# A change to a kernel

A Trainium2 kernel in Tile. Each change is traced through the code before it is run; then its result is given, and at the end why.

## The inputs

From the reference program:

~~~python
D_MODEL = 1024
BATCH = 1
SEQ = 256
DEPTH = 1
HEAD_DIM = 64
HEADS_DIFF = 4
HEADS_MOBA = 8
N_HEADS_TOTAL = HEADS_DIFF + HEADS_MOBA
DIFF_WIDTH = HEADS_DIFF * 2 * HEAD_DIM
MOBA_WIDTH = HEADS_MOBA * HEAD_DIM
MIX_WIDTH = DIFF_WIDTH + MOBA_WIDTH
IN_PROJ_WIDTH = 3 * MIX_WIDTH
DIFF_Q_BLOCK = 128
MOBA_BLOCK = 256
MOBA_TOPK = 3
MOBA_Q_CHUNK = 16
NUM_BUCKETS = 32
MAX_DISTANCE = 2048
N_GROUPS = 4
EXPERTS_PER_GROUP = 8
N_EXPERTS = N_GROUPS * EXPERTS_PER_GROUP
EXPERTS_PER_TOKEN = 2
EXPERT_HIDDEN = 256
DISPATCH_CHUNK = 256
RMS_EPS = 1e-6
NEG_INF = -1e30
DEPTH_2 = 2
N_MIXERS = 2
NORM_EPS = 1e-6
D_RNN = 128 * round(4 * D_MODEL / (3 * 128))
LRU_BLOCKS = 16
LRU_BLOCK = D_RNN // LRU_BLOCKS
LRU_C = 8.0
CONV_WIDTH = 4
FOX_HEADS = 16
FOX_HEAD_DIM = D_MODEL // FOX_HEADS
QUERY_BLOCK = 128
PEER_HEADS = 8
PEER_KEYS = 128
PEER_EXPERTS = PEER_KEYS * PEER_KEYS
PEER_TOPK = 16
PEER_QDIM = 256
PEER_HALF = PEER_QDIM // 2
TOKEN_CHUNK = 128
def setup_inputs(seed=0):
    out = dict(first_inputs(seed))
    for name, value in second_inputs(seed + 1).items():
        if name != "x":
            out[name + "_2"] = value
    return out
def setup_inputs(seed=0):
    import zlib
    import numpy as np
    out = dict(_drawn_inputs(seed))
    spreads = {}
    factors = {'lambda_q1': 8.0,
     'moba_q_g': 3.332,
     'moba_k_g': 3.183,
     'l0_mix_norm_g_2': 2.948,
     'l0_lru_conv_b_2': 3.394,
     'l0_lru_ra_b_2': 8.0,
     'l0_lru_ri_b_2': 8.0,
     'l0_ffn_norm_g_2': 4.503,
     'l0_ffn_mod_b_2': 5.556,
     'l1_mix_norm_g_2': 8.0,
     'l1_mix_mod_b_2': 8.0,
     'l1_fox_f_b_2': 2.713,
     'l1_fox_q_norm_g_2': 8.0,
     'l1_fox_k_norm_g_2': 8.0,
     'l1_ffn_norm_g_2': 4.882,
     'l1_ffn_mod_b_2': 6.735}
    for name, (base, spread) in spreads.items():
        noise = np.random.default_rng([zlib.crc32(name.encode()), seed]).standard_normal(out[name].shape)
        drawn = base * np.exp(spread * noise) if base else spread * noise
        out[name] = __import__('jax').numpy.asarray(drawn.astype(out[name].dtype))
    for name, factor in factors.items():
        out[name] = (out[name] * factor).astype(out[name].dtype)
    return out
~~~

## The kernel

This version passes the check below. Parts that the changes do not touch are left out, as marked.

~~~python
import math
from contextlib import ExitStack
import concourse.bass as bass
import concourse.tile as tile
from concourse import mybir
F32 = mybir.dt.float32
F32R = mybir.dt.float32r
BF16 = mybir.dt.bfloat16
I32 = mybir.dt.int32
U32 = mybir.dt.uint32
AF = mybir.ActivationFunctionType
ALU = mybir.AluOpType
AX = mybir.AxisListType
PSUM = bass.MemoryType.PSUM
DRAM = bass.MemoryType.DRAM
P = 128
T = 256
D = 1024
EPS = 1e-6
NEG = -1e30
def view(x, offset, ap):
    return bass.AP(tensor=x.tensor, offset=x.offset + offset, ap=ap)
# ... lines 23 to 29 left out
class Kern:
    def __init__(self, ctx, tc, io):
        self.ctx, self.tc, self.nc, self.io = ctx, tc, tc.nc, io
        nc = self.nc
        self.cp = ctx.enter_context(tc.tile_pool(name="cp", bufs=1))
        self.sp = ctx.enter_context(tc.tile_pool(name="sp", bufs=2))
        self.pt = ctx.enter_context(tc.tile_pool(name="pt", bufs=2, space=PSUM))
# ... lines 37 to 41 left out
    def consts(self):
# ... lines 43 to 46 left out
        self.ident = cp.tile([P, P], F32, name="ident")
        nc.vector.tensor_scalar(self.ident, jp, 0.0, None, op0=ALU.is_equal)
# ... lines 49 to 57 left out
    def pool(self, ctx, name, bufs=1, **kw):
        return ctx.enter_context(self.tc.tile_pool(name=name, bufs=bufs, reuse_waits="tile", **kw))
    def stream(self, ctx, slots):
        self.wp = self.pool(ctx, "wp", slots)
        self.hp = self.pool(ctx, "hp")
    def raw(self, n=2048):
        return self.wp.tile([P, 2048], F32, tag="w", name="w")[:, :n]
    def load(self, src, n=2048):
        v = self.raw(n)[:src.shape[0]]
        if len(src.shape) == 3:
            v = v[:, :src.shape[1] * src.shape[2]].rearrange("p (a b) -> p a b", a=src.shape[1])
        self.nc.sync.dma_start(v, src)
        return v
# ... lines 71 to 79 left out
        for _ in self.rsqrt_steps(*a):
# ... lines 81 to 104 left out
    def norm_T(self, scale, bias=None, parts=True, h=None, ws=None):
        nc, sp = self.nc, self.sp
        ss = sp.tile([P, 2], F32, tag="n_ss", name="n_ss")
        junk = self.raw().bitcast(BF16)[:, :2 * D].rearrange("p (a b) -> p a b", a=2)
        nc.scalar.activation(junk[:, 0], self.x[0], AF.Square, accum_out=ss[:, 0:1])
        nc.vector.scalar_tensor_tensor(junk[:, 1], self.x[1], 1.0, self.x[1], op0=ALU.mult, op1=ALU.mult,
                                       accum_out=ss[:, 1:2])
        if ws is not None:
            ws.first(2)
        rs = sp.tile([P, 2], F32, tag="n_rs", name="n_rs")
        self.rsqrt(rs, ss, 1.0 / D, EPS)
        xpt = self.raw().rearrange("p (a b c) -> p a b c", a=2, b=8)
        xp = [xpt[:, t] for t in range(2)]
        nc.scalar.activation(xp[0], self.x[0].rearrange("t (p k) -> t k p", k=8), AF.Copy, scale=rs[:, 0:1])
        nc.vector.tensor_scalar(xp[1], self.x[1].rearrange("t (p k) -> t k p", k=8), rs[:, 1:2], None, op0=ALU.mult)
        if h is None:
            h = self.raw().rearrange("p (a b) -> p a b", a=8)
        hi = lo = None
        if parts:
            hi = self.hp.tile([P, 8, T], F32R, tag="hi", name="hi")
            lo = self.hp.tile([P, 8, T], F32R, tag="lo", name="lo")
        def part(k2):
            self.split(hi[:, 2 * k2:2 * k2 + 2], lo[:, 2 * k2:2 * k2 + 2], h[:, 2 * k2:2 * k2 + 2])
        for k2 in range(4):
            ps = self.pt.tile([P, 2, 2, P], F32, tag="tr", name="n_tr")
            for kk in range(2):
                for t in range(2):
                    nc.tensor.transpose(ps[:, kk, t, :], xp[t][:, 2 * k2 + kk, :], self.ident)
            for kk in range(2):
                k = 2 * k2 + kk
                o = h[:, k, :].rearrange("p (a b) -> p a b", a=2)
                if k2 % 2 == 0:
                    b = 0.0 if bias is None else bias[:, k:k + 1]
                    nc.scalar.activation(o, ps[:, kk], AF.Identity, bias=b, scale=scale[:, k:k + 1])
                elif bias is None:
                    nc.vector.tensor_scalar(o, ps[:, kk], scale[:, k:k + 1], None, op0=ALU.mult)
                else:
                    nc.vector.tensor_scalar(o, ps[:, kk], scale[:, k:k + 1], bias[:, k:k + 1],
                                            op0=ALU.mult, op1=ALU.add)
            if parts and k2:
                part(k2 - 1)
            if ws is not None and k2 % 2 == 0:
                ws.low()
        if parts:
            part(3)
        return h, hi, lo, xp
# ... lines 151 to 154 left out
class Stream:
    def __init__(self, K, srcs, ahead=3, raw=3, count=None):
        self.K, self.srcs, self.ahead, self.done, self.out = K, srcs, ahead, 0, {}
        self.raw, self.loaded, self.count = raw, [], count or 2 * len(srcs)
    def load(self, upto):
        while len(self.loaded) < min(upto, len(self.srcs)):
            src = self.srcs[len(self.loaded)]
            self.loaded.append(src(self.K) if callable(src) else self.K.load(src, 2048))
# ... lines 163 to 187 left out
    def low(self):
        if self.lows:
            j = self.done - len(self.lows)
            hi, lo = self.out[j]
# ... lines 192 to 195 left out
def attend(K, aw, S, units):
    nc = K.nc
    def unit(halves, t, diff, finish):
# ... lines 199 to 221 left out
        rc = aw.tile([P, 2], F32, tag="rc", name="rc")
        nc.vector.reciprocal(rc, sm)
        if diff is not None:
            c1 = aw.tile([P, 1], F32, tag="c1", name="c1")
            nc.vector.tensor_mul(c1, rc[:, 1:2], diff)
            nc.vector.tensor_scalar(Pr[:, 1, :nk], Pr[:, 1, :nk], c1, None, op0=ALU.mult)
            nc.vector.scalar_tensor_tensor(Pr[:, 0, :nk], Pr[:, 0, :nk], rc[:, 0:1], Pr[:, 1, :nk], op0=ALU.mult, op1=ALU.add)
        else:
            nc.scalar.activation(Pr[:, 0, :nk], Pr[:, 0, :nk], AF.Copy, scale=rc[:, 0:1])
# ... lines 231 to 233 left out
        tr = K.pt.tile([P, 2, 2, P], F32, tag="tr", name="ptr")
        for r in range(nr):
            for j in range(t + 1):
                nc.tensor.transpose(tr[:, r, j, :], Pr[:, r, j * P:(j + 1) * P], K.ident)
        yield
        PT = aw.tile([P, 2, 2, P], F32, tag="PT", name="PT", bufs=2)
        nc.scalar.activation(PT[:, :nr, :t + 1], tr[:, :nr, :t + 1], AF.Copy)
        yield
        yield from finish(PT)
    todo, live = list(units), []
# ... lines 244 to 252 left out
def steps(g, n=1):
    for _ in range(n):
        next(g, None)
def project(K, acc, ws, y, n):
    for i in range(n):
        w = ws.get(i)
# ... lines 259 to 262 left out
def finish_rows(go, done, pr, s0, s1):
# ... lines 264 to 271 left out
    for _ in pr:
        pass
def residual(K, acc, gate):
    nc = K.nc
    for t in range(2):
        for h in range(2):
            xs = K.x[t][:, h * 512:(h + 1) * 512]
            if gate is None:
                nc.vector.tensor_add(xs, acc[t][h], xs)
            else:
                g = K.raw(512)
                nc.vector.tensor_mul(g, acc[t][h], gate[:, h * 512:(h + 1) * 512])
                (nc.gpsimd if t else nc.vector).tensor_tensor(out=xs, in0=g, in1=xs, op=ALU.add)
# ... lines 285 to 291 stand in the diff
        order = ((0, "qd", 0), (1, "kd", 1), (2, "vd", None), (3, "qm", 2), (4, "km", 3), (5, "vm", None))
        ws = Stream(K, [view(w_in, c * 512 + 4 * k4 * W, [[8 * W, P], [W, 4], [1, 512]]) for c, _, _ in order for k4 in range(2)])
        g1 = K.col(io["norm1_g"], "g1")
        ws.load(2)
        rb = ap_.tile([32, 12], F32, name="rb")
        nc.gpsimd.dma_start(rb, io["rel_bias"])
        gq = ap_.tile([P, 4], F32, name="gq")
        for i, n in enumerate(("diff_q_g", "diff_k_g", "moba_q_g", "moba_k_g")):
            for r in range(2):
                nc.gpsimd.dma_start(gq[64 * r:64 * r + 64, i:i + 1], view(io[n], 0, [[1, 64], [1, 1]]))
        gsub = ap_.tile([P, 1], F32, name="gsub")
        nc.gpsimd.dma_start(gsub, view(io["diff_sub_g"], 0, [[1, P], [1, 1]]))
# ... lines 304 to 316 left out
        _, hi, lo, _ = K.norm_T(g1, ws=ws)
# ... lines 318 to 320 left out
        def tables():
            nc.vector.tensor_scalar(anti, ja, 0.0, None, op0=ALU.is_equal)
            ptb = K.pt.tile([P, 512], F32, tag="tr", name="ptb")
# ... lines 324 to 334 left out
            pg = K.pt.tile([P, 512], F32, tag="tr", name="pg")
# ... lines 336 to 341 left out
            lp = tmp[:1, 896:1024].rearrange("p (a b) -> p a b", a=2)
            nc.vector.tensor_mul(lp, lr[:, 0:2, :], lr[:, 2:4, :])
            ls = ap_.tile([1, 2], F32, name="ls")
            nc.vector.reduce_sum(ls, lp, axis=AX.X)
# ... lines 346 to 348 left out
            nc.vector.tensor_scalar(lam1, lam1, -(0.8 - 0.6), None, op0=ALU.add)
            yield
            plam = K.pt.tile([P, 512], F32, tag="tr", name="plam")
            nc.tensor.matmul(plam[:, 0:1], K.ones[0:1, :], lam1, start=True, stop=True)
            nc.vector.tensor_copy(nlam, plam[:, 0:1])
            tb0 = [K.raw(1536).rearrange("p (a b) -> p a b", a=6) for _ in range(2)]
            for i in range(2):
                nc.sync.dma_start(tb0[i], view(gd, 6 * i * 383, [[1, P], [383, 6], [1, 256]]))
            yield
            yield
            for j in range(6):
                pf = K.pt.tile([P, 512], F32, tag="tr", name="pf")
                nc.tensor.matmul(pf, anti, tb0[j // 3][:, 2 * (j % 3):2 * (j % 3) + 2, :], start=True, stop=True)
                nc.scalar.activation(tb.rearrange("p a b -> p (a b)")[:, 512 * j:512 * j + 512], pf, AF.Copy)
# ... lines 363 to 366 left out
        def post(ps, name, gi, pool):
            if gi is None:
                nc.scalar.activation(vv[name][0], ps[0], AF.Copy)
                nc.vector.tensor_copy(vv[name][1], ps[1])
                return
            ssn = aw.tile([P, 2, 8], F32, tag="ssn", name="ssn")
            sqs = []
            for t in range(2):
                sq = aw.tile([P, 8, 64], F32, tag="sq", name="sq")
                nc.scalar.activation(sq, ps[t], AF.Square)
                sqs.append(sq)
            yield
            for t in range(2):
                nc.vector.reduce_sum(ssn[:, t, :], sqs[t], axis=AX.X)
            rr = aw.tile([P, 16], F32, tag="rr", name="rr")
            yield
# ... lines 383 to 389 stand in the diff
            yield
            for t in range(2):
                tr = pool.tile([P, 4, P], F32, tag="acc", name="qtr")
                for i in range(4):
                    nc.tensor.transpose(tr[:, i, :], res[t][:, 2 * i:2 * i + 2, :], K.ident)
                o = qk[name][:, :, t * P:(t + 1) * P]
                if t == 0:
                    nc.scalar.activation(o, tr, AF.Copy, scale=gq[:, gi:gi + 1])
                    yield
                else:
                    nc.vector.tensor_scalar(o, tr, gq[:, gi:gi + 1], None, op0=ALU.mult)
        def chunk(i, pool, hook):
            ps = [pool.tile([P, 512], F32, tag="acc", name="acc") for _ in range(2)]
            for j in range(4):
                w = ws.get(4 * i + j)
                for t in range(2):
                    for k in range(2):
                        kk = 2 * j + k
                        K.mm3(ps[t], (hi[:, kk, t * P:(t + 1) * P], lo[:, kk, t * P:(t + 1) * P]),
# ... lines 409 to 412 left out
        with ExitStack() as c1:
# ... lines 414 to 419 left out
            for i in range(3):
                nxt = chunk(i, acc, early)
                for g in (pend,):
                    for _ in g:
# ... lines 424 to 426 left out
        for g in (pend, tabs):
            for _ in g:
# ... lines 429 to 431 left out
        mixT = lambda c, q: (mhi[:, c, q], (mlo if c < 4 else hi)[:, c, q])
        yd = {}
        def diff_done(c, t):
            def f(PT):
                o = K.pt.tile([P, P], F32, tag="tr", name="do")
# ... lines 437 to 439 left out
                if c == 0:
                    yd[t] = aw.tile([P, 4, P], F32, tag="yd", name="yd")
                nc.scalar.activation(yd[t][:, c, :], o, AF.Copy)
# ... lines 443 to 445 left out
                sq = aw.tile([P, 4, P], F32, tag="sq", name="sqd")
                nc.scalar.activation(sq, yd[t], AF.Square)
                yield
                s4 = aw.tile([P, 4], F32, tag="s4", name="s4")
                nc.vector.reduce_sum(s4, sq, axis=AX.X)
                r4 = aw.tile([P, 4], F32, tag="r4", name="r4")
# ... lines 452 to 456 left out
                tr = K.pt.tile([P, 4, P], F32, tag="tr", name="dtr")
                for i in range(4):
                    nc.tensor.transpose(tr[:, i, :], yn[:, i, :], K.ident)
                yield
                q = slice(t * P, (t + 1) * P)
                nc.scalar.activation(mhi[:, 0:4, q], tr, AF.Copy, scale=gsub)
                nc.vector.scalar_tensor_tensor(mlo[:, :, q], tr, gsub, mhi[:, 0:4, q].bitcast(F32), op0=ALU.mult, op1=ALU.subtract)
            return f
        def moba_done(c, t):
            def f(PT):
                o = K.pt.tile([P, P], F32, tag="tr", name="mo")
# ... lines 468 to 485 left out
        att = attend(K, aw, [ps2.tile([P, 256], F32, name=f"S{r}") for r in range(2)], units)
# ... lines 487 to 490 left out
        with ExitStack() as c2:
# ... lines 492 to 498 left out
            for i in range(3, 6):
                nxt = chunk(i, accB, late)
                for _ in pend:
# ... lines 502 to 504 left out
            for _ in pend:
                pass
            wo = Stream(K, [view(w_out, 2 * j * P * D, [[D, P], [P * D, 2], [1, D]]) for j in range(4)], ahead=2)
            wo.load(2)
        while done[0] < 26:
            go(1)
        ps3 = K.pool(ctx, "ps3", space=PSUM)
        acc = [[ps3.tile([P, 512], F32, tag=f"op{t}{h}", name="op") for h in range(2)] for t in range(2)]
        finish_rows(go, done, project(K, acc, wo, mixT, 8), 28, 34)
        residual(K, acc, None)
CAP = 32
# ... lines 516 to 522 stand in the diff
        g2 = K.col(io["norm2_g"], "g2")
        rg = mp.tile([P, 8, 4], F32, name="rg")
        nc.scalar.dma_start(rg, view(io["router_group"], 0, [[32, P], [4, 8], [1, 4]]))
        re = mp.tile([P, 4, 8, 8], F32, name="re")
        nc.scalar.dma_start(re, view(io["router_expert"], 0, [[64, P], [8 * D, 4], [8, 8], [1, 8]]))
        iot = mp.tile([P, 256], F32, name="iot")
        nc.gpsimd.iota(iot, pattern=[[1, 256]], base=0, channel_multiplier=0, allow_small_or_imprecise_dtypes=True)
        slotp = mp.tile([P, 8], F32, name="slotp")
        nc.gpsimd.iota(slotp, pattern=[[P, 8]], base=0, channel_multiplier=1, allow_small_or_imprecise_dtypes=True)
        md = mod_steps(K, ctx, "l0_mix", [pm.tile([P, 512], F32, tag="gu", name="md") for i in range(2)], 8)
        steps(md, 3)
        h = mp.tile([P, 8, T], F32, name="h")
        _, _, _, xp = K.norm_T(g2, parts=False, h=h)
        steps(md, 2)
# ... lines 537 to 543 stand in the diff
        for t in range(2):
            (nc.scalar.copy if t else nc.vector.tensor_copy)(xs_[:, t], xp[t])
        pl = pm.tile([P, 512], F32, tag="sm", name="pl", bufs=1)
        for k in range(8):
            nc.tensor.matmul(pl[:36, :T], rw[:, k, :], h[:, k, :], start=k == 0, stop=k == 7)
        LT = K.raw(T)[:36]
        nc.scalar.activation(LT, pl[:36, :T], AF.Copy)
        pl = K.pt.tile([P, 2, 36], F32, tag="tr", name="plT")
        for t in range(2):
            nc.tensor.transpose(pl[:, t, :], LT[:, t * P:(t + 1) * P], K.ident[:36, :36])
# ... lines 554 to 556 left out
        gm = mp.tile([P, 2, 8], F32, name="gm")
        gi = mp.tile([P, 2, 8], U32, name="gi")
# ... lines 559 to 561 left out
        ex = mp.tile([P, 2, 4], F32, name="ex")
        nc.vector.tensor_sub(ex, L[:, :, 0:4], gm[:, :, 0:1].to_broadcast([P, 2, 4]))
        nc.scalar.activation(ex, ex, AF.Exp)
        pg = mp.tile([P, 2], F32, name="pg")
        nc.vector.reduce_sum(pg, ex, axis=AX.X)
        nc.vector.reciprocal(pg, pg)
        gf = mp.tile([P, 2], F32, name="gf")
        nc.vector.tensor_copy(gf, gi[:, :, 0])
        pen = mp.tile([P, 2, 4], F32, name="pen")
# ... lines 571 to 573 left out
        ME = mp.tile([P, 2, 32], F32, name="ME")
        nc.vector.tensor_tensor(out=ME.rearrange("p t (g e) -> p t g e", g=4), in0=L[:, :, 4:].rearrange("p t (g e) -> p t g e", g=4),
                                in1=pen[:, :, :, None].to_broadcast([P, 2, 4, 8]), op=ALU.add)
        ev = mp.tile([P, 2, 8], F32, name="ev")
        ei = mp.tile([P, 2, 8], U32, name="ei")
# ... lines 579 to 581 left out
        ef = mp.tile([P, 2, 2], F32, name="ef")
        nc.vector.tensor_copy(ef, ei[:, :, 0:2])
        wt = mp.tile([P, 2, 2], F32, name="wt")
        e1 = mp.tile([P, 2], F32, name="e1")
        nc.vector.tensor_sub(e1, ev[:, :, 1], ev[:, :, 0])
        nc.scalar.activation(e1, e1, AF.Exp)
        den = mp.tile([P, 2], F32, name="den")
        nc.vector.tensor_scalar(den, e1, 1.0, None, op0=ALU.add)
        nc.vector.reciprocal(den, den)
        nc.vector.tensor_mul(wt[:, :, 0], den, pg)
        nc.vector.tensor_mul(wt[:, :, 1], wt[:, :, 0], e1)
        oh = mp.tile([P, 2, 2, 32], F32, name="oh")
        for t in range(2):
            for c in range(2):
                nc.vector.tensor_scalar(oh[:, t, c, :], iot[:, 0:32], ef[:, t, c:c + 1], None, op0=ALU.is_equal)
        M = mp.tile([P, 2, 32], F32, name="M")
        nc.vector.tensor_add(M, oh[:, :, 0, :], oh[:, :, 1, :])
        pp = pm.tile([P, 2, 32], F32, tag="sm", name="pp", bufs=1)
# ... lines 600 to 602 left out
        pq = mp.tile([P, 2, 2, 32], F32, name="pq")
        nc.vector.tensor_tensor(out=pq, in0=oh, in1=pp[:, :, None, :].to_broadcast([P, 2, 2, 32]), op=ALU.mult)
        pos = mp.tile([P, 2, 2], F32, name="pos")
        nc.vector.reduce_sum(pos, pq, axis=AX.X)
        over = mp.tile([P, 2, 2], F32, name="over")
        nc.vector.tensor_scalar(over, pos, float(CAP), None, op0=ALU.is_ge)
        slot = mp.tile([P, 2, 2], F32, name="slot")
        nc.vector.scalar_tensor_tensor(slot, ef, float(CAP), pos, op0=ALU.mult, op1=ALU.add)
        nc.vector.scalar_tensor_tensor(slot, over, 1e6, slot, op0=ALU.mult, op1=ALU.add)
# ... lines 612 to 615 left out
        nov = mp.tile([1, 1], I32, name="nov")
# ... lines 617 to 629 left out
        def gather_part(g, o, k):
            if k == 0:
                XG[g] = mp.tile([P, 2, 8, P], F32, name=f"XG{g}", tag="XG", bufs=3)
            ps = pm.tile([P, 2, 256], F32, tag="y", name="gx")
            for kk in range(2):
                for t in range(2):
                    nc.tensor.matmul(ps[:, kk, :], xs_[:, t, k + kk, :], o[:, t, :], start=t == 0, stop=t == 1)
            for kk in range(2):
                dst, src, gain = XG[g][:, :, k + kk, :], ps[:, kk, :].rearrange("p (a b) -> p a b", a=2), g2[:, k + kk:k + kk + 1]
                if k % 4:
                    nc.scalar.activation(dst, src, AF.Copy, scale=gain)
# ... lines 641 to 645 left out
        SW = mp.tile([P, 2, 2, T], F32, name="SW")
        for i, src in enumerate((slot, wt)):
            ps = K.pt.tile([P, 2, 2, P], F32, tag="tr", name="swp")
            for c in range(2):
                for t in range(2):
                    nc.tensor.transpose(ps[:, c, t, :], src[:, t, c:c + 1].to_broadcast([P, P]), K.ident)
            nc.scalar.activation(SW[:, i].rearrange("p c (a b) -> p c a b", a=2), ps, AF.Copy)
        YS, CW = {}, {}
        def expert_in(i):
            W = {}
            for n in ("w_gate", "w_up", "w_down"):
                for r in range(4):
                    e = (4 * i + r) * D * 256
                    W[n, r] = K.load(view(io[n], e, [[2048, P], [D, 2], [1, D]] if n == "w_down" else [[2048, P], [256, 8], [1, 256]]), 2048)
            x = XG[i // 2][:, i % 2]
            gu = pm.tile([P, 512], F32, tag="gu", name="gu")
            for j, n in enumerate(("w_gate", "w_up")):
                for k in range(8):
                    for r in range(4):
                        s = r * CAP
                        nc.tensor.matmul(gu[s:s + CAP, j * 256:j * 256 + 256], x[:, k, s:s + CAP], W[n, r][:, k, :],
                                         start=k == 0, stop=k == 7, tile_position=(0, s))
            sl = mw.tile([P, 256], F32, tag="sl", name="sl")
            nc.scalar.activation(sl, gu[:, 0:256], AF.Silu)
            hid = mw.tile([P, 2, P], F32, tag="hid", name="hid")
            nc.vector.tensor_mul(hid, sl.rearrange("s (p k) -> s k p", k=2), gu[:, 256:].rearrange("s (p k) -> s k p", k=2))
            f = mw.tile([P, 2, T], F32, tag="cwf", name="cwf")
            CW[i] = mw.tile([P, T], F32, tag="cw", name="cw", bufs=4)
            nc.vector.scalar_tensor_tensor(f, SW[:, 0], slotp[:, i:i + 1], SW[:, 1], op0=ALU.is_equal, op1=ALU.mult)
            nc.vector.tensor_add(CW[i], f[:, 0, :], f[:, 1, :])
            return W, hid
        def expert_out(i, W, hid):
            ps = K.pt.tile([P, 2, P], F32, tag="tr", name="htr")
            for k in range(2):
                nc.tensor.transpose(ps[:, k, :], hid[:, k, :], K.ident)
            hT = mw.tile([P, 2, P], F32, tag="hidT", name="hidT")
            nc.scalar.activation(hT, ps, AF.Copy)
            YS[i] = XG[i // 2][:, i % 2].rearrange("p a b -> p (a b)")
            for h_ in range(2):
                y = pm.tile([P, 512], F32, tag="y", name="y")
                for k in range(2):
                    for r in range(4):
                        s = r * CAP
                        nc.tensor.matmul(y[s:s + CAP, :], hT[:, k, s:s + CAP], W["w_down", r][:, k, h_ * 512:h_ * 512 + 512],
                                         start=k == 0, stop=k == 1, tile_position=(0, s))
                if h_:
                    nc.scalar.activation(YS[i][:, 512:], y, AF.Copy)
                else:
                    nc.vector.tensor_copy(YS[i][:, :512], y)
        def combine(i):
            for t in range(2):
                for h_ in range(2):
                    ps = pm.tile([P, 512], F32, tag="sm" if h_ else "cb", name="cb", bufs=1)
# ... lines 699 to 704 stand in the diff
            if g < 3 and j == 0:
                o = build_oh(g + 1)
            cur = expert_in(i)
            if g < 3:
                for k in range(4 * j, 4 * j + 4, 2):
                    gather_part(g + 1, o, k)
            if i > 1:
                combine(i - 2)
# ... lines 713 to 754 stand in the diff
    nc.scalar.activation(K.c, K.c, AF.Silu)
def mod_steps(K, ctx, name, banks, ahead=2):
    nc, io = K.nc, K.io
    w, b = io[name + "_mod_w_2"], io[name + "_mod_b_2"]
    acc = K.pool(ctx, "md_" + name).tile([P, 768], F32, name="macc")
    cols = K.md[name] = K.cp.tile([P, 4, 8], F32, name="mc_" + name)
    d = K.md_rows[name] = K.dp.tile([3, D], F32, name="md_" + name)
    nc.gpsimd.dma_start(cols[:, 3, :], view(io[name + "_norm_g_2"], 0, [[8, P], [1, 8]]))
    for j in range(4):
        for o, at, n in ((0, 512 * j, 512), (512, 2 * D + 256 * j, 256)):
            nc.gpsimd.dma_start(acc[32 * j:32 * j + 32, o:o + n], view(b, at, [[0, 32], [1, n]]))
    srcs = [view(w, k * 3 * D, [[24 * D, P], [1, 2 * D]]) for k in range(8)]
    srcs += [view(w, k * 3 * D + 2 * D, [[24 * D, P], [3 * D, 2], [1, D]]) for k in range(0, 8, 2)]
    def run():
        pieces = []
        for i in range(len(srcs)):
            while len(pieces) < min(i + 1 + ahead, len(srcs)):
                pieces.append(K.load(srcs[len(pieces)]))
# ... lines 773 to 778 left out
            if i % 8 == 7 or i == len(srcs) - 1:
                o, n, to = (0, 512, 0) if i < 8 else (512, 256, 2 * D)
                nc.vector.tensor_add(acc[:, o:o + n], banks[i // 8][:, :n], acc[:, o:o + n])
                nc.gpsimd.dma_start(view(d, to, [[n, 4], [1, n]]), acc[0:P:32, o:o + n])
            if i == 9:
                nc.gpsimd.dma_start(cols[:, 0:2, :], view(d, 0, [[8, P], [D, 2], [1, 8]]))
                nc.gpsimd.tensor_tensor(out=cols[:, 2, :], in0=cols[:, 1, :], in1=cols[:, 3, :], op=ALU.mult)
                nc.gpsimd.tensor_tensor(out=cols[:, 2, :], in0=cols[:, 2, :], in1=cols[:, 3, :], op=ALU.add)
# ... lines 787 to 791 left out
def gate_rows(K, name, gate):
    K.nc.sync.dma_start(gate, view(K.md_rows[name], 2 * D, [[0, P], [1, D]]))
    return gate
RN, LB, NB = 1408, 88, 16
AH, SL = 3, 9
ORDER = tuple((k, "xxxxgggggg"[:i].count(k)) for i, k in enumerate("xxxxgggggg"))
EARLY = 5
LK = 96
def lru(K):
    nc, io, sp, tc = K.nc, K.io, K.sp, K.tc
    with ExitStack() as ctx:
        K.stream(ctx, SL)
        lp = K.pool(ctx, "lp")
        lw = K.pool(ctx, "lw", 2)
        W = 2 * RN
        CH = 4 * LB
        pieces = {"x": lambda n: [view(io["l0_lru_in_w_2"], n * CH + 4 * k4 * W, [[8 * W, P], [W, 4], [1, CH]]) for k4 in range(2)],
                  "g": lambda n: [view(io["l0_lru_in_w_2"], RN + 256 * n, [[8 * W, P], [W, 8], [1, min(256, RN - 256 * n)]])]}
# ... lines 810 to 812 left out
            srcs += pieces[kind](n)
        ws = Stream(K, srcs, ahead=AH, raw=2, count=2 * len(srcs) - 1)
        ws.load(2)
        sA, sB = mod_cols(K, "l0_mix")
        prm = lp.tile([P, LB], F32, name="prm")
        nc.gpsimd.dma_start(prm[0:64, :], view(io["l0_lru_conv_w_2"], 0, [[LB, 64], [1, LB]]))
# ... lines 819 to 831 stand in the diff
        def params():
            pp = K.pt.tile([P, P], F32, tag="tr", name="prt")
            nc.tensor.transpose(pp[:LB, :], prm, K.ident)
            nc.vector.tensor_copy(pc, pp[:LB, :])
            nc.vector.tensor_scalar(hb.rearrange("p a b -> p (a b)"), pc[:, 80:112], 0.5, None, op0=ALU.mult)
            lam = pc[:, 112:128]
            e = lp.tile([LB, 4, NB], F32, name="lae")
# ... lines 839 to 843 left out
            nc.vector.scalar_tensor_tensor(la, e[:, 1], -4.0, e[:, 0], op0=ALU.mult, op1=ALU.add)
        hs = lp.tile([P, RN // P, T], F32, name="hs")
# ... lines 846 to 850 left out
        def chunk(i, pool, hooks):
            ps = [pool.tile([P, CH], F32, tag="acc", name="lacc", bufs=4) for _ in range(2)]
            for j in range(4):
                w = ws.get(first["x", i] + j)
                for k in range(2):
                    for t in range(2):
                        kk = 2 * j + k
                        K.mm3(ps[t], (hi[:, kk, t * P:(t + 1) * P], lo[:, kk, t * P:(t + 1) * P]),
# ... lines 859 to 861 left out
            nc.scalar.activation(rows[:, 0], ps[0], AF.Copy)
            nc.vector.tensor_copy(rows[:, 1], ps[1])
            return rows
        def chunk_T(i, pool, hooks):
            n = min(2, RN // P - 2 * i)
            ps = pool.tile([P, 2, T], F32, tag="acc", name="gacc", bufs=2 if acc else 4)
            for m in range(n):
                w = ws.get(first["g", i] + m)
                for k in range(8):
                    K.mm3(ps[:, m, :], [z[:, k, :] for z in w], (hi[:, k, :], lo[:, k, :]), k == 0, k == 7)
# ... lines 872 to 875 left out
        def turn(rows, half):
            tr = K.pt.tile([LB, 2, 2, P], F32, tag="tr", name="ltr")
            for b in range(2):
                for t in range(2):
                    nc.tensor.transpose(tr[:, b, t, :], rows[:, t, (2 * half + b) * LB:(2 * half + b + 1) * LB], K.ident)
            return tr.rearrange("p b t q -> p b (t q)")
        def post_x(rows, c):
            xc = xcs[c % 2]
            q = slice(4 * c, 4 * c + 4)
            trs = []
            for half in range(4):
                if half >= 2:
                    for s in range(1, 4):
                        for b in range(2):
                            m = 2 * (half - 2) + b
                            wi = (3 - s) * 16 + 4 * c + m
                            nc.vector.scalar_tensor_tensor(xc[:LB, m, s:], trs[half - 2][:, b, :T - s], pc[:, wi:wi + 1], xc[:LB, m, s:], op0=ALU.mult, op1=ALU.add)
                if 1 <= half < 3:
                    for b in range(2):
                        m = 2 * (half - 1) + b
                        n = 4 * c + m
                        nc.scalar.activation(xc[:LB, m, :], trs[half - 1][:, b, :], AF.Identity, scale=pc[:, 48 + n:49 + n], bias=pc[:, 64 + n:65 + n])
# ... lines 898 to 911 left out
                        g = lg[0].tile([LB, 2, T], F32, tag="tr", name="lg")
# ... lines 913 to 976 left out
        wo = Stream(K, [view(w, 2 * j * P * D, [[D, P], [P * D, 2], [1, D]]) for j in range(5)] + [last_rows], ahead=2, raw=2,
# ... lines 978 to 989 left out
        ws.ahead = 2
# ... lines 991 to 1011 left out
def fox(K):
    nc, io, sp, tc = K.nc, K.io, K.sp, K.tc
    W = 4 * D + 16
    H, E = 16, 64
    with ExitStack() as ctx:
        K.stream(ctx, 9)
        fp = K.pool(ctx, "fp")
        aw = K.pool(ctx, "faw", 2)
        w_in = io["l1_fox_in_w_2"]
        order = (2, 0, 4, 6, 3, 1, 5, 7)
        ws = Stream(K, [view(w_in, c * 512 + 4 * k4 * W + (16 if c > 5 else 0), [[8 * W, P], [W, 4], [1, 512]])
                        for c in order for k4 in range(2)])
        ws.load(2)
        sA, sB = mod_cols(K, "l1_mix")
# ... lines 1026 to 1036 left out
        _, hi, lo, _ = K.norm_T(sA, sB, ws=ws)
# ... lines 1038 to 1045 left out
            ps = K.pt.tile([P, 512], F32, tag="tr", name="fps")
# ... lines 1047 to 1051 left out
            pz = K.pt.tile([P, 512], F32, tag="tr", name="pz")
# ... lines 1053 to 1065 left out
            pc = K.pt.tile([P, 512], F32, tag="tr", name="pc")
# ... lines 1067 to 1088 left out
        def chunk_T(i, pool, hook):
            ps = [pool.tile([P, 2, T], F32, tag="acc", name="foacc") for _ in range(2)]
            wt = []
# ... lines 1092 to 1100 left out
        def post_qk(ps, half, qi, pool):
# ... lines 1102 to 1114 left out
            for t in range(2):
                qn = aw.tile([P, 8, 66], F32, tag=f"qn{t}", name="fqn", bufs=1)
# ... lines 1117 to 1122 left out
            for t in range(2):
                for g in range(2):
                    tr = pool.tile([66, 4, P], F32, tag="acc", name="fqtr")
# ... lines 1126 to 1158 left out
                o = K.pt.tile([P, P], F32, tag="tr", name="fmo")
# ... lines 1160 to 1165 left out
                y = aw.tile([P, P], F32, tag="fy", name="fy", bufs=2)
# ... lines 1167 to 1198 left out
        wo = Stream(K, [view(w, 2 * j * P * D, [[D, P], [P * D, 2], [1, D]]) for j in range(4)], ahead=2)
# ... lines 1200 to 1210 left out
def peer(K, L):
    nc, io, sp, tc = K.nc, K.io, K.sp, K.tc
    pre = f"l{L}_peer_"
    with ExitStack() as ctx:
# ... lines 1215 to 1225 left out
        sA, sB = mod_cols(K, f"l{L}_ffn")
# ... lines 1227 to 1256 left out
            ps = K.pt.tile([P, 4, P], F32, tag="tr", name="n_tr")
# ... lines 1258 to 1286 left out
            ps = K.pt.tile([P, 2, T], F32, tag="tr", name="pq")
# ... lines 1288 to 1307 left out
        ps = K.pt.tile([P, 2, T], F32, tag="tr", name="pq")
# ... lines 1309 to 1469 left out
            ps = K.pt.tile([P, 3, P], F32, tag="tr", name="eTp")
# ... lines 1471 to 1568 left out
        wt = K.pool(ctx, "wt")
# ... lines 1570 to 1591 left out
            ps = K.pt.tile([P, 4, P], F32, tag="tr", name="wps")
# ... lines 1593 to 1604 left out
        flow, turn_ = [], [0]
# ... lines 1606 to 1636 left out
        def load(e):
            if e < P:
                rows_[e] = gp.tile([P, D], F32, tag="g", name="vr")
                nc.sync.dma_start(rows_[e], view(io[pre + "v_2"], e * P * D, [[D, P], [1, D]]))
        his, ws = {}, {}
        def vparts(e):
            if e < P and e not in his:
                his[e] = vp.tile([P, D], F32R, tag="vh", name="vh")
                lo = gp.tile([P, D], F32R, tag="g", name="vl")
                K.split(his[e], lo, rows_[e])
                rows_[e] = lo
        def wparts(e):
            if e < P:
                ws[e] = [vp.tile([P, T], F32R, tag=n, name=n) for n in ("whi", "wlo")]
                K.split(*ws[e], Wt[:, e, :])
        for e in range(AHEAD):
            load(e)
# ... lines 1654 to 1662 left out
        nc.vector.tensor_scalar(eidh, eid[:, 0], float(D // DG), float(D // DG - 1), op0=ALU.mult, op1=ALU.add)
        gacc = vp.tile([P, DG], F32, tag="gacc", name="gacc", bufs=1)
        got, todo = [], list(range(P))
        def slot():
            n = todo.pop(0)
            got.append((n, vp.tile([P, DG], F32, tag="gv", name="gv", bufs=6)))
            fetch(got[-1][1], table, eidh[:, n // TK, n % TK:n % TK + 1])
        def mix():
# ... lines 1671 to 1674 left out
            else:
                nc.vector.scalar_tensor_tensor(gacc, g, w, gacc, op0=ALU.mult, op1=ALU.add)
        acc = [px.tile([P, 2, 512], F32, tag=f"xr{t}", name="dacc") for t in range(2)]
        def dense(e):
            vh, vl, w = his.pop(e), rows_.pop(e), ws.pop(e)
# ... lines 1680 to 1691 left out
        for e in range(P):
            load(e + AHEAD)
# ... lines 1694 to 1711 left out
ODVE = ((), (0, 1, 2, 3))
def body(ctx, tc, *args):
    io = {}
    for name, a in zip(_INS, args):
        io[name] = a[0] if len(a.shape) > 1 and a.shape[0] == 1 and name != "c_2" else a
    out = args[len(_INS)][0]
# ... lines 1718 to 1725 stand in the diff
    peer(K, 1)
    for t in range(2):
        (K.nc.sync, K.nc.scalar)[t].dma_start(out[t * P:(t + 1) * P, :], K.x[t])
_INS = [
    'x', 'norm1_g', 'w_in', 'diff_q_g', 'diff_k_g', 'lambda_q1',
    'lambda_k1', 'lambda_q2', 'lambda_k2', 'diff_sub_g', 'moba_q_g', 'moba_k_g',
    'rel_bias', 'w_out', 'norm2_g', 'router_group', 'router_expert', 'w_gate',
    'w_up', 'w_down', 'c_2', 'l0_mix_norm_g_2', 'l0_mix_mod_w_2', 'l0_mix_mod_b_2',
# ... lines 1734 to 1741 left out
def kernel(**inputs):
# ... lines 1743 to 1756 left out
    with _tile.TileContext(nc) as tc, ExitStack() as ctx:
# ... lines 1758 to 1760 left out
~~~

## The check

Each version is built for the chip and then run in the instruction-level simulator with its race detector on. The run must end, and the outputs must be finite and agree with the reference within bounds. A version can fail by a data race, a semaphore race, a deadlock, NaN or inf, wrong values, a read of memory that it has not written, or a refusal by the build. The simulator fills memory that was never written with NaN and refuses most reads of bytes that still belong to an earlier tile. Tile gives a tile its slot at its first write; tiles of one tag take their slots in the order in which the code first writes them, while other ready work may be reordered; a deadlock over slots is found when the kernel is built. The race detector takes semaphore waits and drains, with what follows from them, as order. Queue order serves between TensorE's matmuls and transposes, except in the row-tile case below; on another engine it does not order a compute instruction's write after an earlier compute instruction's read, whatever the distance. It also counts as data races, when nothing orders them, two engines on one PSUM bank and 32-partition quadrant, reads included; two matmuls from different row tiles of one tiling mode into one bank and quadrant; and two Pool instructions in which different Q7 cores both read or both write the same 16 partitions, the cores being counted from each operand's start partition. A wait on an engine's compute instruction covers its earlier compute instructions. Most reads of SBUF or PSUM bytes last written under another tensor's name are refused, padding included.

## Change 1, to the kernel above

~~~diff
--- before.py
+++ after.py
@@ -285,7 +285,6 @@
 def block1_attention(K):
     nc, io, sp, cp, tc = K.nc, K.io, K.sp, K.cp, K.tc
     with ExitStack() as ctx:
-        K.stream(ctx, 10)
         ap_ = K.pool(ctx, "at")
         aw = K.pool(ctx, "aw", 2)
         w_in, w_out, W = io["w_in"], io["w_out"], 3072
@@ -383,7 +382,7 @@
             yield from K.rsqrt_steps(rr, ssn.rearrange("p a b -> p (a b)"), 1.0 / 64, EPS)
             res = []
             for t in range(2):
-                qn = aw.tile([P, 8, 64], F32, tag=f"qn{t}", name="qn")
+                qn = aw.tile([P, 8, 64], F32, tag=f"qn{t}", name="qn", bufs=1)
                 nc.vector.tensor_mul(qn, ps[t].rearrange("p (a b) -> p a b", a=8),
                                      rr[:, 8 * t:8 * t + 8, None].to_broadcast([P, 8, 64]))
                 res.append(qn)
@@ -516,7 +515,6 @@
 def block1_moe(K):
     nc, io, sp, tc = K.nc, K.io, K.sp, K.tc
     with ExitStack() as ctx:
-        K.stream(ctx, 15)
         mp = ctx.enter_context(tc.tile_pool(name="mp", bufs=1, reuse_waits="tile"))
         mw = ctx.enter_context(tc.tile_pool(name="mw", bufs=2, reuse_waits="tile"))
         pm = ctx.enter_context(tc.tile_pool(name="pm", bufs=2, space=PSUM, reuse_waits="tile"))
@@ -537,7 +535,7 @@
         rw = mp.tile([P, 8, 36], F32, name="rw")
         nc.vector.tensor_copy(rw[:, :, 0:4], rg)
         nc.vector.tensor_copy(rw[:, :, 4:].rearrange("p k (g e) -> p k g e", g=4), re.rearrange("p g k e -> p k g e"))
-        xs_ = K.hp.tile([P, 2, 8, P], F32, tag="h", name="xs")
+        xs_ = K.hp.tile([P, 2, 8, P], F32, tag="hi", name="xs")
         L = mp.tile([P, 2, 36], F32, name="L")
         Lg = mp.tile([P, 2, 8], F32, name="Lg")
         nc.vector.memset(Lg, NEG)
@@ -699,6 +697,40 @@
                     nc.tensor.matmul(ps, CW[i][:, t * P:(t + 1) * P], YS[i][:, h_ * 512:h_ * 512 + 512], start=True, stop=True)
                     xs = K.x[t][:, h_ * 512:h_ * 512 + 512]
                     nc.vector.tensor_add(xs, ps, xs)
+        def past():
+            n = nc.values_load(nov, min_val=0, max_val=512)
+            with tc.If(n > 0):
+                wo = mp.tile([P, 2, 2], F32, name="wo")
+                nc.vector.tensor_mul(wo, wt, over)
+                WO = mp.tile([P, 2, 32], F32, name="WO")
+                for t in range(2):
+                    nc.vector.tensor_scalar(WO[:, t], oh[:, t, 0, :], wo[:, t, 0:1], None, op0=ALU.mult)
+                    nc.vector.scalar_tensor_tensor(WO[:, t], oh[:, t, 1, :], wo[:, t, 1:2], WO[:, t], op0=ALU.mult, op1=ALU.add)
+                for e in range(32):
+                    W = [K.load(view(io[m], e * D * 256, [[2048, P], [256, 8], [1, 256]]), 2048) for m in ("w_gate", "w_up")]
+                    wd = K.load(view(io["w_down"], e * D * 256, [[2048, P], [D, 2], [1, D]]), 2048)
+                    for t in range(2):
+                        gu = pm.tile([P, 512], F32, tag="gu", name="fgu")
+                        for j in range(2):
+                            for k in range(8):
+                                nc.tensor.matmul(gu[:, j * 256:j * 256 + 256], h[:, k, t * P:(t + 1) * P], W[j][:, k, :],
+                                                 start=k == 0, stop=k == 7)
+                        sl = mw.tile([P, 256], F32, tag="sl", name="fsl")
+                        nc.scalar.activation(sl, gu[:, 0:256], AF.Silu)
+                        nc.vector.tensor_scalar(sl, sl, WO[:, t, e:e + 1], None, op0=ALU.mult)
+                        hid = mw.tile([P, 2, P], F32, tag="hid", name="fhid")
+                        nc.vector.tensor_mul(hid, sl.rearrange("s (p k) -> s k p", k=2), gu[:, 256:].rearrange("s (p k) -> s k p", k=2))
+                        ps = K.pt.tile([P, 2, P], F32, tag="tr", name="fhtr")
+                        for k in range(2):
+                            nc.tensor.transpose(ps[:, k, :], hid[:, k, :], K.ident)
+                        hT = mw.tile([P, 2, P], F32, tag="hidT", name="fhidT")
+                        nc.scalar.activation(hT, ps, AF.Copy)
+                        for q in range(2):
+                            y = pm.tile([P, 512], F32, tag="y", name="fy")
+                            for k in range(2):
+                                nc.tensor.matmul(y, hT[:, k, :], wd[:, k, q * 512:q * 512 + 512], start=k == 0, stop=k == 1)
+                            xs = K.x[t][:, q * 512:q * 512 + 512]
+                            nc.vector.tensor_add(xs, y, xs)
         prev, o = None, None
         for i in range(8):
             g, j = divmod(i, 2)
@@ -713,42 +745,11 @@
             if prev:
                 expert_out(i - 1, *prev)
             prev = cur
+            if i == 2:
+                past()
         combine(6)
         expert_out(7, *prev)
         combine(7)
-        n = nc.values_load(nov, min_val=0, max_val=512)
-        with tc.If(n > 0):
-            wo = mp.tile([P, 2, 2], F32, name="wo")
-            nc.vector.tensor_mul(wo, wt, over)
-            WO = mp.tile([P, 2, 32], F32, name="WO")
-            for t in range(2):
-                nc.vector.tensor_scalar(WO[:, t], oh[:, t, 0, :], wo[:, t, 0:1], None, op0=ALU.mult)
-                nc.vector.scalar_tensor_tensor(WO[:, t], oh[:, t, 1, :], wo[:, t, 1:2], WO[:, t], op0=ALU.mult, op1=ALU.add)
-            for e in range(32):
-                W = [K.load(view(io[m], e * D * 256, [[2048, P], [256, 8], [1, 256]]), 2048) for m in ("w_gate", "w_up")]
-                wd = K.load(view(io["w_down"], e * D * 256, [[2048, P], [D, 2], [1, D]]), 2048)
-                for t in range(2):
-                    gu = pm.tile([P, 512], F32, tag="gu", name="fgu")
-                    for j in range(2):
-                        for k in range(8):
-                            nc.tensor.matmul(gu[:, j * 256:j * 256 + 256], h[:, k, t * P:(t + 1) * P], W[j][:, k, :],
-                                             start=k == 0, stop=k == 7)
-                    sl = mw.tile([P, 256], F32, tag="sl", name="fsl")
-                    nc.scalar.activation(sl, gu[:, 0:256], AF.Silu)
-                    nc.vector.tensor_scalar(sl, sl, WO[:, t, e:e + 1], None, op0=ALU.mult)
-                    hid = mw.tile([P, 2, P], F32, tag="hid", name="fhid")
-                    nc.vector.tensor_mul(hid, sl.rearrange("s (p k) -> s k p", k=2), gu[:, 256:].rearrange("s (p k) -> s k p", k=2))
-                    ps = K.pt.tile([P, 2, P], F32, tag="tr", name="fhtr")
-                    for k in range(2):
-                        nc.tensor.transpose(ps[:, k, :], hid[:, k, :], K.ident)
-                    hT = mw.tile([P, 2, P], F32, tag="hidT", name="fhidT")
-                    nc.scalar.activation(hT, ps, AF.Copy)
-                    for q in range(2):
-                        y = pm.tile([P, 512], F32, tag="y", name="fy")
-                        for k in range(2):
-                            nc.tensor.matmul(y, hT[:, k, :], wd[:, k, q * 512:q * 512 + 512], start=k == 0, stop=k == 1)
-                        xs = K.x[t][:, q * 512:q * 512 + 512]
-                        nc.vector.tensor_add(xs, y, xs)
 def mod_setup(K):
     nc, io = K.nc, K.io
     K.c = K.col(io["c_2"], "c")
@@ -819,13 +820,13 @@
         for i, n in enumerate(("conv_b", "ra_b", "ri_b", "lambda")):
             nc.gpsimd.dma_start(prm[64 + 16 * i:80 + 16 * i, :], view(io[f"l0_lru_{n}_2"], 0, [[LB, 16], [1, LB]]))
         gw = lp.tile([LK, 2, NB, LB], F32, name="gw")
-        nc.gpsimd.memset(gw[64:LK], 0.0)
+        xcs = [lp.tile([LK, 4, T], F32, name=f"xc{i}") for i in range(2)]
+        _, hi, lo, _ = K.norm_T(sA, sB, ws=ws)
+        nc.vector.memset(gw[64:LK], 0.0)
+        for z in xcs:
+            nc.vector.memset(z[64:LK], 0.0)
         for i, n in enumerate(("ra_w", "ri_w")):
             nc.gpsimd.dma_start(gw[:LB, i], view(io[f"l0_lru_{n}_2"], 0, [[LB, LB], [LB * LB, NB], [1, LB]]))
-        xcs = [lp.tile([LK, 4, T], F32, name=f"xc{i}") for i in range(2)]
-        for z in xcs:
-            nc.gpsimd.memset(z[64:LK], 0.0)
-        _, hi, lo, _ = K.norm_T(sA, sB, ws=ws)
         pc = lp.tile([LB, P], F32, name="pc")
         hb = lp.tile([LB, 2, NB], F32, name="hb")
         la = lp.tile([LB, NB], F32, name="la")
@@ -1718,8 +1719,10 @@
     K = Kern(ctx, tc, io)
     for t in range(2):
         (K.nc.sync, K.nc.scalar)[t].dma_start(K.x[t], io["x"][t * P:(t + 1) * P, :])
-    block1_attention(K)
-    block1_moe(K)
+    with ExitStack() as c:
+        K.stream(c, 13)
+        block1_attention(K)
+        block1_moe(K)
     lru(K)
     peer(K, 0)
     fox(K)
~~~

### Trace

1. The hunks, in order.
 - `K.stream(ctx, 10)` leaves attention: `wp` tag `w` and `hp` no longer belong to that block.
 - `qn0` and `qn1` in `aw` go from two buffers to one.
 - `K.stream(ctx, 15)` leaves the MoE block.
 - `xs_` moves from tag `h` to tag `hi` of `hp`.
 - The overflow code becomes `past()`. It uses tags `w`, `gu`, `sl`, `hid`, `tr`, `hidT`, `y`, and `K.x`.
 - `past()` is called after trip i = 2 and no longer after `combine(7)`.
 - In `lru` the memsets of `gw[64:LK]` and `xcs` move from Pool to Vector and stand after `norm_T`; the `gw` loads follow them.
 - `body` opens one stream of 13 slots around both blocks.

2. Pool nesting. `K.stream(c, 13)` enters `wp` and `hp` before either block's own ExitStack. Attention's pools close inside `c`, then the MoE block's pools open and close, and `c` closes before `lru(K)`, which opens its own `K.stream(ctx, SL)`. The opens and closes nest properly, and `K.wp` and `K.hp` are set before `ws.load(2)` in attention.

3. Space. One `w` slot is 2048 × 4 = 8192 bytes per partition. In attention, stream plus hi and lo was 80 + 16 = 96 KiB and is now 104 + 16 = 120 KiB. Each `qn` is 8 × 64 × 4 = 2 KiB, so 4 KiB comes back, for a net +20 KiB. In MoE the figure was 120 + 8 = 128 KiB and is now 104 + 16 = 120 KiB. Attention's other pools are partly in left-out lines, so no total against about 208 KiB can be formed. The printed large tiles (qk, vv, tb, mixing output, sq, PT, yd) suggest roughly 60 KiB beside x and constants, which leaves room.

4. `qn` with one buffer. Could one post need two live tiles of a tag? `qn0` is written for t = 0 and `qn1` for t = 1, each under its own tag. The readers are `nc.tensor.transpose(tr[:, i, :], res[t][:, 2 * i:2 * i + 2, :], K.ident)` in the same generator. The printed loops run `for _ in g` or `for _ in pend` to exhaustion between chunks, so the readers of one post precede the next post's write in code. A later `qn0` only waits for four transposes.

5. `xs_` under tag `hi`. Size: 2 × 8 × 128 × 4 = 8192 bytes, equal to `[P, 8, T]` in F32R. Is attention's `hi` still needed? Its last readers are `mixT` in `project(K, acc, wo, mixT, 8)`, all before the MoE code. MoE calls `norm_T(g2, parts=False, h=h)`, which allocates no `hi`. So `xs_` waits for the projection matmuls. Are all its bytes written under its name? The copies fill `xs_[:, t]` for t = 0 and 1, the whole tile, before `gather_part` reads it.

6. MoE start with 13 slots. `mod_steps(..., 8)` has ahead = 8: trip 0 loads 9 pieces, trip 1 makes 10, trip 2 makes 11. `norm_T` takes `junk` (12th) and `xpt` (13th). Piece 12 at trip 3 is the 14th tile and needs a freed slot. Pieces 1 to 3 are consumed by matmuls of trips 0 to 2 (the reading lines are left out), which do not depend on `norm_T`. Attention's tail tiles free through its projection. No cycle is visible.

7. Expert loads with 13 slots. Expert 0 takes 12 tiles. At expert 1, its predecessor's four `w_down` tiles are live until `expert_out(0)`, which stands after `expert_in(1)`: 4 + 4 gate + 4 up = 12, one more for the first `w_down`, and the second must wait. It waits for the gate matmuls of expert 1, whose loads are all earlier on the tag and whose `XG[0]` exists. The matmuls need no `w_down`. With 15 slots the demand was 16 as well, so a wait of this kind already existed. It holds for a middle trip and for expert 7.

8. `past()` at i = 2. Which tiles live across it? `prev = cur` holds expert 2's four `w_down` tiles and `hid` of expert 2, and `expert_out(2)` reads them on trip 3. Free `w` slots: 13 − 4 = 9. Each e takes three tiles, two weights and `wd`, whose readers are all inside the same trip, so 96 loads cycle over 9 slots. This is a deadlock only if slots were handed out in strict rotation; slots come from a free pool, at the first write, so the held four are skipped.

9. Other tags in `past()`. `hid` has two buffers: one held by expert 2, the other freed by `expert_out(1)`, which stands before the call. Each `fhid` is read by its transposes before the next is written, so one slot suffices. `sl` and `hidT` hold nothing across the call. PSUM: `gu(2)` is read by `Silu` and `tensor_mul` before it, and `y(1)` is evacuated by `expert_out(1)`. Both buffers of `gu` and `y` are then available, and `tr` likewise. `cb` and `sm` are unused inside.

10. Values. `h`, `wt`, `over`, `oh` and `nov` are produced before the expert loop under their own `mp` names. `build_oh` is in left-out lines; the printed call stores its result in `o`, not in `oh`. `wo` and `WO` are first written inside the conditional and read only there. `K.x` receives sums: `combine(0)` before, the overflow next, combines 1 to 7 later, all `nc.vector.tensor_add(xs, ..., xs)`. The order changes only rounding. `XG` and `YS` are not touched inside.

11. The conditional in the middle. Its instructions form a discrete unit, so later loads for expert 3 cannot enter it. Whether or not the branch is taken, Tile derives the waits of later users of `w`, `hid` and `gu`; the construct is the same as in the passing code, now with tiles live across it. The expert matmuls use `tile_position=(0, s)`, different column tiles of one row tile, and the full matmuls in `past()` write other tiles.

12. `lru`. Vector writes `gw[64:96]`, then DMAs write `gw[:88]`: the overlap of rows 64 to 87 is a tracked write after write, so the weights land last and rows 88 to 95 stay zero. `xcs` gets rows 64 to 95 zeroed before `post_x` writes `xc[:LB]`. A start at partition 64 with 32 rows is legal for Vector. `norm_T` touches neither tensor. No Pool memset remains here, so no Pool pair is introduced.

13. Weighing. No printed line gives a certain fault. The riskiest new access is the 96 loads of `past()` around expert 2's live `w_down` and `hid`. It closes by 9 free slots against 3 needed, and by `expert_out(i - 1, *prev)` having released the other `hid` before the call. Left over are the attention total, up 20 KiB and not fully countable, and slots held across a conditional. Forecast: the version passes, with a slot deadlock or a space refusal the likeliest failures.

Verdict before the run: it passes the check (chance of passing: 77 in 100).

### Result

The version deadlocked.

~~~text
DeadlockException: Deadlock detected!
Tile w_2360 (needed by I-2352, BassTileConditionalBlock from kernel.py::702) is waiting for a slot of tag 'w' (without tag= or offset=, a tile's tag is its name) of pool 'wp' (bufs=13); only 4 of that tag's slots are held (by w_2205, w_2207, w_2209, w_2211), but this control-flow block can't start until as many are free as its body uses.
If the tiles on a line above must be live at the same time, raise bufs= for their tag or give some of them another tag.
  line 1760, in kernel: with _tile.TileContext(nc) as tc, ExitStack() as ctx:
~~~

## Trying a fix

The message says that `w_2360`, needed by the conditional block, waits on tag `w` of `wp` (13 buffers) while four slots are held; the block starts only when as many slots are free as its body uses. The holders are likely expert 2's `W["w_down", r]`: after `prev = cur`, their reader `expert_out(2)` stands on trip 3, behind `past()`. Nine slots are free, and the body's 96 loads evidently claim more. Step 8 of the trace counted three per expert instead. The added call at `i == 2` set this off. One buffer of `hid` is held likewise. A repair must place the readers of both before the block. Running `expert_out(2)` first does so and keeps the early call and the 13 slots; moving `past()` to the end would give up the first.

~~~diff
--- before.py
+++ after.py
@@ -747,4 +747,6 @@
             prev = cur
             if i == 2:
+                expert_out(i, *prev)
+                prev = None
                 past()
         combine(6)
~~~

All 13 `w` slots and both `hid` buffers can free before the block. Trip 3 finds `prev` empty, so expert 2 is not emitted twice, and `combine(2)` still follows on trip 4. `YS[2]` overwrites only the half of `XG[1]` that `expert_in(2)` has read. What remains is a tile of another shared tag held by a left-out line, or a space or race fault that the deadlock hid; the printed tags show none, so a pass is likely. Chance of passing: 80 in 100.

The patched version passed the check.

The run confirms that the block starts once `expert_out(2)` stands before it; the patched version was not run on a chip. The patch cures the fault for the check and keeps the early call and the 13 slots. It gives up having expert 3's input matmuls between expert 2's input and output in code order. No run tested tag `hid` alone, so a block there stays an inference. The try's "must" was too strict: the message also offers another tag for some of the tiles, and no run tried that.

## Why change 1 failed

The message gives the deciding rule: a control-flow block waits until as many slots of a tag are free as its whole body uses, so reuse inside the body does not help it start. The wait closes into a cycle when the held tiles' reader stands behind the block and cannot be reordered ahead of it. Before the change the block stood after `combine(7)`, where `expert_out(7, *prev)` had already read the last `w_down` tiles.

On a chip. The build stops while the instructions are being ordered, so no program exists and nothing reaches a chip.

The trace in hindsight. Step 8 went wrong. It found the right tiles, but treated the loads inside the conditional like ordinary loads that recycle slots one trip at a time. That was assumed without a check. Step 11 called the block "a discrete unit" and noted "tiles live across it", yet never asked what slots such a unit must have before it starts. Step 8 was also wrong to say that only strict rotation of the slots could deadlock, and step 13 repeated the false closing count, "9 free slots against 3 needed".

Step 9 fails in the same way with "one slot suffices". The body makes 64 `fhid` tiles of tag `hid`, which has two buffers, and one held expert 2's `hid` until `expert_out(2)`. By the same rule this tag would probably block too. No run tested that alone, and the patched version frees both buffers before the block.

To carry over. When a control-flow block stands between a tile's write and a later reader, count, for each tag whose held tiles the body does not itself use, the slots held across the block and compare the rest with what the whole body uses, capped at `bufs`, since the block needs them free before it starts.
